# A change to a kernel

A Trainium2 kernel in Tile for eight cores. Each change is traced through the code before it is run; then its result is given, and at the end why.

## The inputs

From the reference program:

~~~python
D_MODEL = 1024
BATCH = 1
SEQ = 512
DEPTH = 1
CHUNK = 64
MIX_WIDTH = D_MODEL
CONV_W = MIX_WIDTH // 2
LRU_W = MIX_WIDTH - CONV_W
N_CONV_HEADS = 8
N_LRU_HEADS = 8
CONV_HD = CONV_W // N_CONV_HEADS
LRU_HD = LRU_W // N_LRU_HEADS
SHORT_CONV_K = 3
LRU_CONV_K = 4
LRU_C = 8.0
N_IN = 3 * CONV_W + 2 * LRU_W
PEER_HEADS = 8
PEER_TOPK = 16
N_KEYS = 128
N_EXPERTS = N_KEYS * N_KEYS
PEER_DK = 128
PEER_DK_HALF = PEER_DK // 2
PEER_BLOCK = 128
EPS = 1e-6
kernel_name = "hybrid_conv_rglru_peer_adaln_block"
_drawn_inputs = setup_float32
def setup_float32(seed: int = 0) -> dict:
    key = jax.random.key(0)
    ks = jax.random.split(key, 24)
    f32 = jnp.float32
    L = DEPTH
    def nrm(k, shape, scale):
        return jax.random.normal(k, shape, f32) * scale
    a8 = jax.random.uniform(ks[13], (L, N_LRU_HEADS, LRU_HD), f32, 0.9, 0.999)
    a_base = a8 ** (1.0 / LRU_C)
    lru_lambda = jnp.log(a_base) - jnp.log1p(-a_base)
    return {
        "x": nrm(ks[0], (BATCH, SEQ, D_MODEL), 1.0),
        "c": nrm(ks[1], (BATCH, D_MODEL), 1.0),
        "w_ada": nrm(ks[2], (L, D_MODEL, 6 * D_MODEL), 0.5 * D_MODEL ** -0.5),
        "b_ada": nrm(ks[3], (L, 6 * D_MODEL), 0.02),
        "norm1_g": 1.0 + nrm(ks[4], (L, D_MODEL), 0.02),
        "w_in": nrm(ks[5], (L, D_MODEL, N_IN), D_MODEL ** -0.5),
        "conv_a_w": nrm(ks[6], (L, SHORT_CONV_K, CONV_W), SHORT_CONV_K ** -0.5),
        "conv_b_w": nrm(ks[7], (L, LRU_CONV_K, LRU_W), LRU_CONV_K ** -0.5),
        "conv_b_b": nrm(ks[8], (L, LRU_W), 0.02),
        "w_r": nrm(ks[9], (L, N_LRU_HEADS, LRU_HD, LRU_HD), LRU_HD ** -0.5),
        "b_r": nrm(ks[10], (L, N_LRU_HEADS, LRU_HD), 0.02),
        "w_i": nrm(ks[11], (L, N_LRU_HEADS, LRU_HD, LRU_HD), LRU_HD ** -0.5),
        "b_i": nrm(ks[12], (L, N_LRU_HEADS, LRU_HD), 0.02),
        "lru_lambda": lru_lambda,
        "gn_a": 1.0 + nrm(ks[14], (L, CONV_W), 0.02),
        "gn_b": 1.0 + nrm(ks[15], (L, LRU_W), 0.02),
        "w_out": nrm(ks[16], (L, MIX_WIDTH, D_MODEL), MIX_WIDTH ** -0.5),
        "norm2_g": 1.0 + nrm(ks[17], (L, D_MODEL), 0.02),
        "w_q": nrm(ks[18], (L, D_MODEL, PEER_HEADS * PEER_DK), D_MODEL ** -0.5),
        "sub_keys": nrm(ks[19], (L, PEER_HEADS, 2, N_KEYS, PEER_DK_HALF), PEER_DK_HALF ** -0.5),
        "expert_u": nrm(ks[20], (L, N_EXPERTS, D_MODEL), D_MODEL ** -0.5),
        "expert_v": nrm(ks[21], (L, N_EXPERTS, D_MODEL), PEER_HEADS ** -0.5),
        "final_g": 1.0 + nrm(ks[22], (D_MODEL,), 0.02),
    }
def setup_float32(seed=0):
    import zlib
    import numpy as np
    out = dict(_drawn_inputs(seed))
    spreads = {}
    factors = {'norm1_g': 5.495,
     'conv_b_b': 3.281,
     'b_r': 53.912,
     'b_i': 48.931,
     'gn_a': 22.112,
     'gn_b': 53.321,
     'norm2_g': 29.417,
     'final_g': 22.299}
    for name, (base, spread) in spreads.items():
        noise = np.random.default_rng([zlib.crc32(name.encode()), seed]).standard_normal(out[name].shape)
        drawn = base * np.exp(spread * noise) if base else spread * noise
        out[name] = __import__('jax').numpy.asarray(drawn.astype(out[name].dtype))
    for name, factor in factors.items():
        out[name] = (out[name] * factor).astype(out[name].dtype)
    return out
def setup_inputs():
    return {k: jnp.asarray(v).astype(jnp.bfloat16) for k, v in setup_float32(0).items()}
~~~

## The kernel

This version passes the check below. Parts that the changes do not touch are left out, as marked.

~~~python
from concourse import mybir
import concourse.bass as bass
from concourse.masks import make_identity
ALL = ("core_a", "core_b", "hbm")
GROUPS = [list(range(8))]
BF = mybir.dt.bfloat16
HF = mybir.dt.float16
F32 = mybir.dt.float32
I32 = mybir.dt.int32
ACT = mybir.ActivationFunctionType
OP = mybir.AluOpType
AX = mybir.AxisListType
EPS = 1e-6
NEG = -3.0e38
def input_shard_spec():
    return {
        "w_ada": (None, None, ALL),
        "b_ada": (None, ALL),
        "conv_a_w": (None, None, ALL),
        "conv_b_w": (None, None, ALL),
        "conv_b_b": (None, ALL),
        "w_r": (None, ALL, None, None),
# ... lines 23 to 29 left out
def kernel(tc, ins, outs):
    nc = tc.nc
    V, S, T, G = nc.vector, nc.scalar, nc.tensor, nc.gpsimd
    def coll(dst, src, stream=None, **kw):
        with tc.collective(replica_groups=GROUPS, shared_outs=[dst], sems=1, stream=stream) as cc:
            (r,) = cc.sems
            inc = cc.remote_dma_broadcast_einops(dst, src, remote_sem=r, **kw)
            cc.wait_inc(r, inc, acquire=[dst])
    pid = nc.sync.partition_id()
    with tc.sbuf_pool(name="const", bufs=1) as cp, \
# ... lines 40 to 42 left out
        def pa(shape, dt):
            return pp.tile(shape, dt, tag="a", bufs=2, name="psa")
        def pb(shape, dt):
            return pp.tile(shape, dt, tag="b", bufs=2, name="psb")
        def pc(shape, dt):
            return pp.tile(shape, dt, tag="c", bufs=4, name="psc")
        def pu2(shape, dt):
            return pp.tile(shape, dt, tag="u", bufs=2, name="psu")
        idf = cp.tile([128, 128], F32, name="idf")
        make_identity(nc, idf[:])
        with tc.sbuf_pool(name="front", bufs=1) as fp:
            crow = fp.tile([9, 128], BF, name="crow")
# ... lines 55 to 57 left out
            rowsA = fp.tile([32, 128], BF, name="rowsA")
            V.memset(rowsA[:], 0.0)
            rowsB = fp.tile([16, 128], BF, name="rowsB")
            wri = fp.tile([128, 2, 64], BF, name="wri")
            cbr = fp.tile([128, 64], BF, name="cbr")
            fgrow = cp.tile([8, 128], BF, name="fgrow")
# ... lines 64 to 80 left out
            def depend(late, early):
                tc.add_manual_dep(late.ins, early.ins.name,
                                  mybir.DependencyInfo(mybir.DependencyClass.Sync, mybir.DependencyReason.DATA), reason="throttle")
            def bulk(out, in_, window=5):
                d = nc.sync.dma_start(out=out, in_=in_)
                for gd in gates_on:
                    depend(d, gd)
                if len(queue) >= window:
                    tc.add_manual_dep(d.ins, queue[-window].ins.name,
                                      mybir.DependencyInfo(mybir.DependencyClass.Sync, mybir.DependencyReason.DATA), reason="throttle")
                queue.append(d)
                return d
            xt = fp.tile([128, 4, 1024], BF, name="xt")
            def loadx(lo):
                for tt in lo:
                    bulk(xt[:, tt, :], ins["x"][0, tt * 128:(tt + 1) * 128, :])
            wada = wp.tile([128, 8, 768], BF, tag="w16", bufs=2, name="wada")
            for k in range(8):
                bulk(wada[:, k, :], ins["w_ada"][0, k * 128:(k + 1) * 128, :])
            win = fp.tile([128, 8, 5, 64], BF, name="win")
            secs = (1, 3, 2, 4, 0)
            def loadw(slot):
                bulk(win[:, :, slot, :], ins["w_in"][0, :, bass.ds(pid * 64 + secs[slot] * 512, 64)].rearrange("(k p) c -> p k c", p=128))
# ... lines 104 to 106 left out
            def uvtile(nm):
                return wp.tile([128, 1024], BF, tag="uv", bufs=16, name=nm)
            us = []
            xown = fp.tile([128, 2, 256], BF, name="xown")
            def loadu(n, win_=5):
                for i in range(len(us), n):
                    u = uvtile("u")
                    bulk(u[:], ins["expert_u"][0, i * 128:(i + 1) * 128, :], win_)
                    us.append(u)
            keys = fp.tile([128, 4, 2, 2, 64], BF, name="keys")
            wq = wp.tile([128, 8, 1024], BF, tag="w16", bufs=2, name="wq")
            def loadug(lo, hi, gate):
                for i in range(lo, hi):
                    u = uvtile("u")
                    depend(bulk(u[:], ins["expert_u"][0, i * 128:(i + 1) * 128, :], 3), gate)
                    us.append(u)
            def loadwq(lo, hi, gate):
                for k in range(lo, hi):
                    d = bulk(wq[:, k, :], ins["w_q"][0, k * 128:(k + 1) * 128, :], 3)
                    depend(d, gate)
            idh = cp.tile([128, 128], HF, name="idh")
            idb = cp.tile([128, 128], BF, name="idb")
            epst = cp.tile([128, 1], F32, name="epst")
            V.memset(epst[:], EPS)
            dum = cp.tile([128, 1], F32, name="dum")
            def preload(fn):
                S.activation(dum[:], epst[:], fn)
            preload(ACT.Tanh)
            ones = cp.tile([128, 256], BF, name="ones")
            V.memset(ones[:], 1.0)
            qpad = cp.tile([128, 8, 2, 64], HF, name="qpad")
            V.memset(qpad[:], 0.0)
            cin = fp.tile([128, 515], HF, name="cin")
            L = slice(64, 128)
            C = slice(0, 64)
            V.memset(cin[L, 0:3], 0.0)
            cina = fp.tile([128, 514], HF, name="cina")
# ... lines 144 to 146 left out
            id2 = cp.tile([128, 64], BF, name="id2")
            id4 = cp.tile([128, 32], F32, name="id4")
            pair = cp.tile([128, 4, 32], F32, name="pair")
# ... lines 150 to 153 left out
            def warm(n, tag="u"):
                pw = (pc if tag == "c" else pu2)([128, 256], F32)
                for _ in range(2 * n):
                    T.matmul(pw[:], ones[:, 0:128], ones[:], start=True, stop=True)
# ... lines 158 to 160 left out
            ch = fp.tile([128, 8], F32, name="ch")
            V.tensor_scalar(ch[:], cT[:, 0:8], 0.5, None, OP.mult)
            cth = fp.tile([128, 8], F32, name="cth")
            S.activation(cth[:], cT[:, 0:8], ACT.Tanh, scale=0.5)
            lam = fp.tile([128, 1], F32, name="lam")[L, :]
            V.tensor_copy(lam, cT[L, 8:9])
            sm = fp.tile([128, 10], F32, name="sm")
            V.tensor_scalar(sm[L, 0:1], lam, -1.0, None, OP.mult)
            V.tensor_tensor(sm[L, 1:2], sm[L, 0:1], lam, OP.max)
            cact = fp.tile([128, 8], HF, name="cact")
# ... lines 171 to 175 left out
            mhalf = cp.tile([128, 1], F32, name="mhalf")
# ... lines 177 to 179 left out
            par = cp.tile([128, 32], F32, name="par")
# ... lines 181 to 189 left out
            cbh = fp.tile([128, 1], BF, name="cbh")
# ... lines 191 to 194 left out
            hb = fp.tile([128, 2], F32, name="hb")
            V.tensor_tensor(hb[L, :], hbp[L, :], par[L, 15:17], OP.add)
            V.tensor_scalar(hb[L, :], hb[L, :], 0.5, None, OP.mult)
            wg = fp.tile([128, 4, 2, 64], HF, name="wg")
            dg = fp.tile([128, 4, 64], HF, name="dg")
            da = fp.tile([128, 3, 64], HF, name="da")
            for t in range(4):
                V.tensor_scalar(wg[L, t, :, :], wri[L, :, :], par[L, 17 + t:18 + t], None, OP.mult)
            ss = fp.tile([128, 4], F32, name="ss")
            xn = xt[:].bitcast(HF)
            rs = fp.tile([128, 4], F32, name="rs")
            xnT = fp.tile([128, 8, 512], HF, name="xnT")
            def xsq(tt, eng):
                junk = fp.tile([128, 1024], BF, tag="junk", bufs=2, name="junk")
                if eng is S:
                    S.activation(junk[:], xt[:, tt, :], ACT.Square, accum_out=ss[:, tt:tt + 1])
                else:
                    V.scalar_tensor_tensor(junk[:], xt[:, tt, :], 1.0, xt[:, tt, :], OP.mult, OP.mult, accum_out=ss[:, tt:tt + 1])
            def xscale(tt, r):
                V.tensor_scalar(xn[:, tt, :], xt[:, tt, :], r, None, OP.mult)
            def xtr(tt):
                pt = pc([128, 8, 128], HF)
                for dt in range(8):
                    T.transpose(pt[:, dt, :], xn[:, tt, dt * 128:(dt + 1) * 128], idh[:])
                return pt
            def xev(tt, pt, eng):
                if eng is S:
                    S.activation(xnT[:, :, tt * 128:(tt + 1) * 128], pt[:], ACT.Copy)
                else:
                    V.tensor_copy(xnT[:, :, tt * 128:(tt + 1) * 128], pt[:])
# ... lines 225 to 229 left out
            adaown = fp.tile([128, 6], F32, name="adaown")
            gada = V.tensor_tensor(adaown[:], ps[:], par[:, 0:6], OP.add)
            ada = cp.tile([128, 8, 6], F32, name="ada")
# ... lines 233 to 235 left out
            par2 = cp.tile([128, 16], F32, name="par2")
# ... lines 237 to 252 left out
            wout = wp.tile([128, 8, 1024], BF, tag="w16", bufs=2, name="wout")
# ... lines 254 to 268 left out
            UT = wp.tile([128, 8, 2048], BF, name="UT")
            ucount = [0]
            pend = []
            def ut(tag=None):
                i = ucount[0]
                ucount[0] += 1
                pt = (pc if tag == "c" else pu2)([128, 8, 128], BF)
                for dt in range(8):
                    T.transpose(pt[:, dt, :], us[i][:, dt * 128:(dt + 1) * 128], idb[:])
                pend.append((i, pt))
            def uc(eng):
                i, pt = pend.pop(0)
                if eng is S:
                    S.activation(UT[:, :, i * 128:(i + 1) * 128], pt[:], ACT.Copy)
                else:
                    V.tensor_copy(UT[:, :, i * 128:(i + 1) * 128], pt[:])
            rlast = [None]
            def rsqrt(nm, src, scale, n):
                w = fp.tile([128, 2, n], F32, tag="rw" + nm, bufs=1, name="rw" + nm)
                V.tensor_scalar(w[:, 0, :], src, scale, EPS, OP.mult, OP.add)
                rlast[0] = G.tensor_tensor(w[:, 1, :], w[:, 0, :], mhalf[:].to_broadcast([128, n]), OP.pow)
                return w[:, 1, :]
            act = wp.tile([128, 16, 8, 4, 16], BF, name="act")
            umm = []
            ust = {}
            def uone(h, i):
                n = i % 2
                if n == 0:
                    ust[0] = pc([128, 2, 256], F32)
                pu = ust[0]
                while ucount[0] < min(16, i + 3):
                    ut()
                    uc(S)
                for dt in range(8):
                    mm = T.matmul(pu[:, n, :], UT[:, dt, i * 128:(i + 1) * 128], H[:, h, :, dt, :], start=(dt == 0), stop=(dt == 7))
                umm.append(mm)
                if n == 1:
                    S.activation(act[:, i - 1:i + 1, :, 2 * h:2 * h + 2, :].rearrange("p i r t q -> p i r (t q)"),
                                 pu[:].rearrange("p i (r t) -> p i r t", r=8), ACT.Gelu)
            def uphase(h, lo, hi):
                for i in range(2 * lo, 2 * hi):
                    uone(h, i)
            A1 = cp.tile([128, 8], F32, name="A1")
            V.scalar_tensor_tensor(A1[:], sc1, 1.0, par[:, 6:14], OP.add, OP.mult)
            sh1h = cp.tile([128, 8], HF, name="sh1h")
            wins = fp.tile([128, 8, 5, 64], HF, name="wins")
            V.tensor_copy(sh1h[:], sh1)
            A2 = cp.tile([128, 8], F32, name="A2")
            V.scalar_tensor_tensor(A2[:], sc2, 1.0, par2[:, 0:8], OP.add, OP.mult)
            def wscale(lo):
                for k in range(8):
                    if lo and k in (1, 4, 7):
                        S.activation(wins[:, k, lo:lo + 2, :], win[:, k, lo:lo + 2, :], ACT.Copy, scale=A1[:, k:k + 1])
                    else:
                        V.tensor_scalar(wins[:, k, lo:lo + 2, :], win[:, k, lo:lo + 2, :], A1[:, k:k + 1], None, OP.mult)
            zbp = pa([128, 4], F32)
            def zbias(c, m, w):
                for k in range(8):
                    T.matmul(zbp[0:m, c:c + 1], w(k), sh1h[:, k:k + 1], start=(k == 0), stop=(k == 7))
# ... lines 328 to 331 left out
            zb = fp.tile([128, 4], F32, name="zb")
# ... lines 333 to 339 left out
            HS = (slice(0, 256), slice(256, 512))
            def ft(nm, dt=F32, shape=(128, 512)):
                return fp.tile(list(shape), dt, name=nm)
            Z = slice(0, 256)
# ... lines 344 to 349 left out
            def zmm(h, lo):
                z = pc([128, 256], F32)
                for k in range(8):
                    T.matmul(z[:], wins[:, k, lo:lo + 2, :].rearrange("p a b -> p (a b)"), xnT[:, k, HS[h]], start=(k == 0), stop=(k == 7))
                return z
            def gates_mm(h):
                ri = pc([128, 2, 256], F32)
                for w in range(2):
                    for t in range(4):
                        T.matmul(ri[L, w, :], wg[L, t, w, :], cin[L, 256 * h + t:256 * h + t + 256], start=(t == 0), stop=(t == 3))
                xp = pa([128, 256], F32)
                for t in range(4):
                    T.matmul(xp[L, :], dg[L, t, :], cin[L, 256 * h + t:256 * h + t + 256], start=(t == 0), stop=False)
                T.matmul(xp[L, :], cbr[64:65, :], ones[64:65, :], start=False, stop=True)
                return ri, xp
            def ga_tr(h, ri):
                S.activation(tr[L, Z], ri[L, 0, :], ACT.Tanh, scale=0.5, bias=hb[L, 0:1])
                S.activation(ti[L, Z], ri[L, 1, :], ACT.Tanh, scale=0.5, bias=hb[L, 1:2])
            def ga_av(h):
                S.activation(av[L, Z], tr[L, Z], ACT.Exp, scale=sn, bias=sn)
                S.activation(th[L, Z], tr[L, Z], ACT.Tanh, scale=sp, bias=sp)
            def ga_gt(h):
                S.activation(gt[L, Z], gp[L, Z], ACT.Tanh, scale=0.7978845608028654 * 0.044715)
            def gate_dve(h, xp):
                V.scalar_tensor_tensor(iu[L, Z], ti[L, Z], 1.0, xp[L, :], OP.add, OP.mult)
                V.tensor_tensor(m2[L, Z], av[L, Z], av[L, Z], OP.mult)
                V.scalar_tensor_tensor(m2[L, Z], m2[L, Z], 1.0, th[L, Z], OP.add, OP.mult)
            def ev_cin(h, z1):
                V.tensor_scalar(cin[L, 3 + 256 * h:259 + 256 * h], z1[L, :], zb[L, 0:1], None, OP.add)
            def ev_gc(h, z1):
                S.activation(gc[C, Z], z1[C, :], ACT.Identity, bias=zb[C, 0:1])
            def ev_gr(h, z2):
                V.tensor_scalar(gr[L, Z], z2[L, :], zb[L, 1:2], None, OP.add)
            def ev_sq(h, z2):
                S.activation(gp[L, Z], z2[L, :], ACT.Square, bias=zb[L, 1:2])
            def ev_gp(h):
                V.scalar_tensor_tensor(gp[L, Z], gp[L, Z], 1.0 / 0.044715, gr[L, Z], OP.add, OP.mult)
            def ev_cina(h, z2):
                V.scalar_tensor_tensor(cina[C, 2 + 256 * h:258 + 256 * h], z2[C, :], zb[C, 1:2], gc[C, Z], OP.add, OP.mult)
            def zcmm(h):
                zc = pc([64, 2, 256], F32)
                for k in range(8):
                    T.matmul(zc[:, 0, :], wins[:, k, 4, :], xnT[:, k, HS[h]], start=(k == 0), stop=(k == 7))
                for t in range(3):
                    T.matmul(zc[:, 1, :], da[C, t, :], cina[C, 256 * h + t:256 * h + t + 256], start=(t == 0), stop=(t == 2))
                return zc
            def ev_gt(h):
                return V.scalar_tensor_tensor(gt[L, Z], gt[L, Z], 1.0, gr[L, Z], OP.add, OP.mult)
            def msqrt(h):
                S.activation(m2[L, Z], m2[L, Z], ACT.Sqrt, scale=0.25)
            def ev_z3(h, zc):
                S.activation(z3s[C, Z], zc[:, 0, :], ACT.Identity, bias=zb[C, 2:3])
            def lru_a(h):
                V.tensor_tensor(iu[L, Z], iu[L, Z], m2[L, Z], OP.mult)
            def lru_s(h):
                V.tensor_tensor_scan(hs[L, HS[h]], av[L, Z], iu[L, Z], 0.0 if h == 0 else hs[L, 255:256], OP.mult, OP.add)
            def lru_b(h, zc):
                V.tensor_tensor(Y[C, HS[h]], zc[:, 1, :], z3s[C, Z], OP.mult)
                V.scalar_tensor_tensor(Y[L, HS[h]], hs[L, HS[h]], 0.5, gt[L, Z], OP.mult, OP.mult)
            def ynorm_a(h):
                yt = pa([128, 256], F32)
                for t in range(2):
                    tt = h * 2 + t
                    T.transpose(yt[:, t * 128:(t + 1) * 128], Y[:, tt * 128:(tt + 1) * 128], idf[:])
                return yt
            def ynorm_s(h, yt):
                ysq = fp.tile([128, 256], F32, tag="ysq", bufs=2, name="ysq")
                S.activation(ysq[:], yt[:], ACT.Square)
                return ysq
            def ynorm_r(h, ysq):
                ys = fp.tile([128, 4], F32, tag="ys", bufs=2, name="ys")
                V.tensor_reduce(out=ys[:], in_=ysq[:].rearrange("p (a b) -> p a b", b=64), axis=AX.X, op=OP.add)
                if h == 0:
                    return rsqrt("y", ys[:], 1.0 / 64, 4)
                S.activation(ys[:], ys[:], ACT.Sqrt, scale=1.0 / 64, bias=epst[:])
                return ys[:]
            def ynorm_b(h, yt, rv):
                if h:
                    V.reciprocal(rv, rv)
                g = V.tensor_tensor(yn[:, HS[h]].rearrange("p (a b) -> p a b", b=64), yt[:].rearrange("p (a b) -> p a b", b=64),
                                    rv.unsqueeze(2).to_broadcast([128, 4, 64]), OP.mult)
                coll(yr[:, HS[h]], yn[:, HS[h]], stream="pf"[h], rearrange="R (S p) f -> S (R p) f", sizes=dict(S=8))
                return g
            x1 = ft("x1", F32, (128, 2, 256))
            h2s = [cp.tile([128, 8, 32], HF, name="h2_%d" % h) for h in range(2)]
            H = wp.tile([128, 2, 8, 8, 32], HF, name="H")
            x1F = cp.tile([128, 4, 128], F32, name="x1F")
            def yback(h):
                yT = pa([128, 2, 8, 16], HF)
                for t in range(2):
                    tt = h * 2 + t
                    T.transpose(yT[:, t, :, :].rearrange("p r q -> p (r q)"), yr[:, tt * 128:(tt + 1) * 128], idh[:])
                yTs = fp.tile([128, 8, 2, 16], HF, name="yTs%d" % h)
                V.tensor_tensor(yTs[:].rearrange("p r t q -> p t r q"), yT[:],
                                par2[:, 8:16].unsqueeze(1).unsqueeze(3).to_broadcast([128, 2, 8, 16]), OP.mult)
                return yTs
            def mix_mm(h, yTs):
                po = pc([128, 256], F32)
                for r in range(8):
                    for qd in range(4):
                        T.matmul(po[qd * 32:(qd + 1) * 32, :], yTs[:, r, :, :].rearrange("p t q -> p (t q)"),
                                 wout[:, r, qd * 256:(qd + 1) * 256], start=(r == 0), stop=(r == 7), skip_group_check=True,
                                 tile_position=(0, qd * 32))
                return po
            def mix_x(h, po):
                V.tensor_tensor(x1[:, h, :], po[:], g1b[:], OP.mult)
                V.tensor_tensor(x1[:, h, :], x1[:, h, :], xown[:, h, :], OP.add)
            def mix_s(h):
                s2 = fp.tile([128, 1], F32, name="s2_%d" % h)
                jk2 = fp.tile([128, 256], BF, tag="jk2", bufs=1, name="jk2")
                S.activation(jk2[:], x1[:, h, :], ACT.Square, accum_out=s2[:])
                return s2
            def norm2(h, s2):
                sps = pa([128, 1], F32)
                T.matmul(sps[:], pair[:].rearrange("p a b -> p (a b)"), s2[:], start=True, stop=True)
                return sps
            def norm2r(h, sps):
                if h == 0:
                    r2 = fp.tile([128, 1], F32, name="r2")
                    S.activation(r2[:], sps[:], ACT.Sqrt, scale=1.0 / 1024, bias=epst[:])
                    V.reciprocal(r2[:], r2[:])
                    return r2[:]
                return rsqrt("n", sps[:], 1.0 / 1024, 1)
            def norm2b(h, r2):
                xn2 = fp.tile([128, 256], HF, tag="xn2", bufs=2, name="xn2")
                V.tensor_scalar(xn2[:], x1[:, h, :], r2, None, OP.mult)
                return xn2
            def h2_t(h, xn2):
                pT = pa([128, 2, 4, 32], HF)
                for j in range(2):
                    T.transpose(pT[:, j, :, :].rearrange("p a b -> p (a b)"), xn2[:, j * 128:(j + 1) * 128], idh[:])
                return pT
            def h2_e(h, pT):
                hv = fp.tile([128, 4, 2, 32], F32, tag="hv", bufs=1, name="hv")
                V.tensor_tensor(hv[:], pT[:].rearrange("p j a b -> p a j b"),
                                A2[:].rearrange("p (a j) -> p a j", j=2).unsqueeze(3).to_broadcast([128, 4, 2, 32]), OP.mult)
                g = V.tensor_tensor(h2s[h][:], hv[:].rearrange("p a j b -> p (a j) b"), sh2.unsqueeze(2).to_broadcast([128, 8, 32]), OP.add)
                coll(H[:, h, :, :, :].rearrange("p r d t -> p r (d t)"), h2s[h][:].rearrange("p d t -> p (d t)"), stream="pf"[h], repeat="R p f -> S p R f")
                return g
            z1a = zmm(0, 0)
            ev_cin(0, z1a)
            ev_gc(0, z1a)
            z2a = zmm(0, 2)
            zbias(1, 128, lambda k: win[:, k, 2:4, :].rearrange("p a b -> p (a b)"))
            zbias(2, 64, lambda k: win[:, k, 4, :])
            xsq(3, S)
            ri0, xp0 = gates_mm(0)
            xsq(2, V)
            V.tensor_copy(zb[:, 1:2], zbp[:, 1:2])
            V.tensor_copy(zb[0:64, 2:3], zbp[0:64, 2:3])
            ev_sq(0, z2a)
            for t in range(1, 4):
                V.tensor_scalar(da[C, t - 1, :], idf[C, 0:64], par[C, 17 + t:18 + t], None, OP.mult)
            ut()
            rsw = rsqrt("x", ss[:, 2:4], 1.0 / 1024, 2)
            rsgate = rlast[0]
            gpid = nc.gpsimd.partition_id()
            def xown_load(hh):
                for qd in range(4):
                    for t2 in range(2):
                        depend(G.dma_start(out=xown[qd * 32 + t2 * 16:qd * 32 + t2 * 16 + 16, hh, :],
                                    in_=ins["x"][0, bass.ds(gpid * 16 + (hh * 2 + t2) * 128, 16), qd * 256:(qd + 1) * 256]), rsgate)
            xown_load(0)
            ev_gr(0, z2a)
            ev_gp(0)
            ev_cina(0, z2a)
            ga_tr(0, ri0)
            ga_av(0)
            ga_gt(0)
            xscale(2, rsw[:, 0:1])
            xscale(3, rsw[:, 1:2])
            zc0 = zcmm(0)
            pt2 = xtr(2)
            pt3 = xtr(3)
            gate_dve(0, xp0)
            ev_gt(0)
            uc(V)
            xev(2, pt2, V)
            msqrt(0)
            ev_z3(0, zc0)
            xev(3, pt3, S)
            preload(ACT.Tanh)
            ut()
            ut()
            z1b = zmm(1, 0)
            lru_a(0)
            lru_s(0)
            lru_b(0, zc0)
            yt0 = ynorm_a(0)
            z2b = zmm(1, 2)
            uc(V)
            ev_cin(1, z1b)
            ysq0 = ynorm_s(0, yt0)
            ev_gc(1, z1b)
            rv0 = ynorm_r(0, ysq0)
            uc(V)
            ri1, xp1 = gates_mm(1)
            ev_gr(1, z2b)
            ev_sq(1, z2b)
            gy0 = ynorm_b(0, yt0, rv0)
            ev_gp(1)
            ev_cina(1, z2b)
            ga_tr(1, ri1)
            ga_av(1)
            ga_gt(1)
            zc1 = zcmm(1)
            loadug(8, 13, gy0)
            gate_dve(1, xp1)
            rsgate = ev_gt(1)
            xown_load(1)
            yT0 = yback(0)
            msqrt(1)
            ev_z3(1, zc1)
            gps = pc([128, 256], F32)
            for j in range(2):
                for qd in range(4):
                    T.matmul(gps[qd * 32:(qd + 1) * 32, j * 128:(j + 1) * 128], g1c[:, qd * 2 + j:qd * 2 + j + 1].to_broadcast([128, 32]),
                             idf[:], start=True, stop=True, skip_group_check=True, tile_position=(0, qd * 32))
            S.activation(g1b[:], gps[:], ACT.Copy)
            lru_a(1)
            po0 = mix_mm(0, yT0)
            keyT = cp.tile([128, 8, 128], BF, name="keyT")
            kp = pc([128, 8, 128], BF)
            kv = keys[:].rearrange("n a c h d -> n (a c) (h d)")
            for s in range(8):
                T.transpose(kp[:, s, :], kv[:, s, :], idb[:])
            ut()
            mix_x(0, po0)
            s20 = mix_s(0)
            lru_s(1)
            V.tensor_tensor(Y[C, HS[1]], zc1[:, 1, :], z3s[C, Z], OP.mult)
            sps0 = norm2(0, s20)
            r20 = norm2r(0, sps0)
            S.activation(keyT[:], kp[:], ACT.Copy)
            ut()
            xn20 = norm2b(0, r20)
            V.scalar_tensor_tensor(Y[L, HS[1]], hs[L, HS[1]], 0.5, gt[L, Z], OP.mult, OP.mult)
            pT0 = h2_t(0, xn20)
            ut('c')
            yt1 = ynorm_a(1)
            gh0 = h2_e(0, pT0)
            ysq1 = ynorm_s(1, yt1)
            uc(S)
            rv1 = ynorm_r(1, ysq1)
            ut("c")
            ut()
            uc(S)
            preload(ACT.Gelu)
            gy1 = ynorm_b(1, yt1, rv1)
            loadwq(0, 8, gy1)
            uc(V)
            ut("c")
            ut("c")
            ut()
            uc(V)
            uc(V)
            uone(0, 0)
            uc(V)
            uc(S)
            uc(S)
            yT1 = yback(1)
            uone(0, 1)
            po1 = mix_mm(1, yT1)
            mix_x(1, po1)
            s21 = mix_s(1)
            ut()
            uone(0, 2)
            uc(V)
            sps1 = norm2(1, s21)
            r21 = norm2r(1, sps1)
            uone(0, 3)
            xn21 = norm2b(1, r21)
            pT1 = h2_t(1, xn21)
            gh1 = h2_e(1, pT1)
            loadug(13, 16, gh1)
            uone(0, 4)
            blk = cp.tile([128, 8, 16], F32, name="blk")
            oneh8 = cp.tile([8, 8, 16], F32, name="oneh8")
            gFs = cp.tile([128, 2, 128], F32, name="gFs")
            g2row = cp.tile([8, 128], F32, name="g2row")
            fgr = cp.tile([8, 128], F32, name="fgr")
            iotan = cp.tile([128, 128], I32, name="iotan")
            G.iota(iotan[:], pattern=[[1, 128]], base=0, channel_multiplier=0)
            iotab = cp.tile([128, 128], BF, name="iotab")
            iotax = cp.tile([128, 16, 64], BF, name="iotax")
            G.tensor_copy(iotax[:], iotan[:, 0:16].unsqueeze(2).to_broadcast([128, 16, 64]))
            code = cp.tile([128, 54], I32, name="code")
            G.iota(code[:, 0:16], pattern=[[1, 16]], base=0, channel_multiplier=0)
            G.iota(code[:, 16:24], pattern=[[1, 8]], base=16, channel_multiplier=0)
            G.iota(code[:, 24:34], pattern=[[16, 2], [1, 5]], base=32, channel_multiplier=0)
            G.iota(code[:, 34:46], pattern=[[16, 4], [1, 3]], base=64, channel_multiplier=0)
            G.iota(code[:, 46:54], pattern=[[16, 8]], base=128, channel_multiplier=0)
            selw = cp.tile([128, 240], BF, name="selw")
            G.memset(selw[:], 0.0)
            mask2 = cp.tile([128, 2], BF, name="mask2")
            G.memset(mask2[:], 0.0)
            G.memset(mask2[0:64, 0:1], 1.0)
            G.memset(mask2[64:128, 1:2], 1.0)
            qps = [pa([128, 8, 64], F32) for _ in range(2)]
            for k in range(8):
                for hh in range(2):
                    for h in range(2):
                        c0 = hh * 64 + h * 32
                        T.matmul(qps[hh][c0:c0 + 32, :, :].rearrange("p a b -> p (a b)"), h2s[h][:, k, :], wq[:, k, hh * 512:(hh + 1) * 512],
                                 start=(k == 0), stop=(k == 7), skip_group_check=True, tile_position=(0, c0))
            V.tensor_copy(iotab[:], iotan[:])
            V.tensor_copy(qpad[0:64, :, 0, :], qps[0][0:64, :, :])
            S.activation(qpad[64:128, :, 1, :], qps[1][64:128, :, :], ACT.Copy)
            uone(0, 5)
            qTs = [pa([128, 4, 128], HF) for _ in range(2)]
            for s in range(8):
                T.transpose(qTs[s // 4][:, s % 4, :], qpad[:, s, :, :].rearrange("p a b -> p (a b)"), idh[:])
            qbd = cp.tile([128, 8, 128], HF, name="qbd")
            V.tensor_copy(qbd[:, 0:4, :], qTs[0][:])
            V.tensor_copy(qbd[:, 4:8, :], qTs[1][:])
            uone(0, 6)
        with tc.sbuf_pool(name="back", bufs=1, reuse_waits="tile") as bp:
            vs = []
            vdma = []
            for i in range(16):
                v = uvtile("v")
                d = nc.sync.dma_start(out=v[:], in_=ins["expert_v"][0, i * 128:(i + 1) * 128, :])
                if i == 0:
                    depend(d, umm[0])
                vs.append(v)
                vdma.append(d)
            pk = bp.tile([128, 8, 128], F32, name="pk")
            for half in range(2):
                sc = pa([128, 4, 128], F32)
                for s4 in range(4):
                    s = half * 4 + s4
                    T.matmul(sc[:, s4, :], qbd[:, s, :], keyT[:, s, :], start=True, stop=True)
                V.scalar_tensor_tensor(pk[:, half * 4:half * 4 + 4, :].bitcast(I32), sc[:].bitcast(I32), ~0x7F,
                                       iotan[:].unsqueeze(1).to_broadcast([128, 4, 128]), OP.bitwise_and, OP.bitwise_or)
            top = bp.tile([128, 8, 16], F32, name="top")
            def topk(dst, src, shape, tag, segs):
                for s0 in range(0, segs, 2):
                    tmp = {}
                    for s in (s0, s0 + 1):
                        V.max(dst[:, s, 0:8], src[:, s, :])
                    for s in (s0, s0 + 1):
                        tmp[s] = bp.tile(shape, F32, tag=tag, bufs=2, name=tag)
                        V.match_replace(tmp[s][:], dst[:, s, 0:8], src[:, s, :], NEG)
                    for s in (s0, s0 + 1):
                        V.max(dst[:, s, 8:16], tmp[s][:])
            topk(top, pk, [128, 128], "pk2", 8)
            tv = bp.tile([128, 4, 2, 16], F32, name="tv")
            V.tensor_scalar(tv[:].bitcast(I32).rearrange("p a b c -> p (a b c)"), top[:].bitcast(I32).rearrange("p a b -> p (a b)"), ~0x7F, None, OP.bitwise_and)
            tii = bp.tile([128, 128], I32, name="tii")
            V.tensor_scalar(tii[:], top[:].bitcast(I32).rearrange("p a b -> p (a b)"), 0x7F, None, OP.bitwise_and)
            tib = bp.tile([128, 4, 2, 16], BF, name="tib")
            V.tensor_copy(tib[:].rearrange("p a b c -> p (a b c)"), tii[:])
            tibt = bp.tile([128, 16, 128], BF, tag="oa", bufs=2, name="tibt")
            tibx = tibt[:].rearrange("p a b -> p (a b)").rearrange("p (w r s) -> p w r s", w=2, r=16)
            cand = bp.tile([128, 4, 54], F32, name="cand")
            va, vb = tv[:, :, 0, :], tv[:, :, 1, :]
            V.tensor_tensor(cand[:, :, 0:16], vb, va[:, :, 0:1].to_broadcast([128, 4, 16]), OP.add)
            V.tensor_tensor(cand[:, :, 16:24], vb[:, :, 0:8], va[:, :, 1:2].to_broadcast([128, 4, 8]), OP.add)
            V.tensor_tensor(cand[:, :, 24:34].rearrange("p a (r q) -> p a r q", q=5), vb[:, :, 0:5].unsqueeze(2).to_broadcast([128, 4, 2, 5]),
                            va[:, :, 2:4].unsqueeze(3).to_broadcast([128, 4, 2, 5]), OP.add)
            V.tensor_tensor(cand[:, :, 34:46].rearrange("p a (r q) -> p a r q", q=3), vb[:, :, 0:3].unsqueeze(2).to_broadcast([128, 4, 4, 3]),
                            va[:, :, 4:8].unsqueeze(3).to_broadcast([128, 4, 4, 3]), OP.add)
            V.tensor_tensor(cand[:, :, 46:54], va[:, :, 8:16], vb[:, :, 0:1].to_broadcast([128, 4, 8]), OP.add)
            cpk = bp.tile([128, 4, 54], F32, name="cpk")
            V.scalar_tensor_tensor(cpk[:].bitcast(I32), cand[:].bitcast(I32), ~0xFF,
                                   code[:].unsqueeze(1).to_broadcast([128, 4, 54]), OP.bitwise_and, OP.bitwise_or)
            best = bp.tile([128, 4, 16], F32, name="best")
            topk(best, cpk, [128, 54], "cpk2", 4)
            bi = best[:].bitcast(I32).rearrange("p a b -> p (a b)")
            bv = bp.tile([128, 4, 16], F32, name="bv")
            V.tensor_scalar(bv[:].bitcast(I32).rearrange("p a b -> p (a b)"), bi, ~0xFF, None, OP.bitwise_and)
            be = bp.tile([128, 4, 16], F32, name="be")
            V.tensor_tensor(be[:], bv[:], bv[:, :, 0:1].to_broadcast([128, 4, 16]), OP.subtract)
            uone(0, 7)
            uone(0, 8)
            uone(0, 9)
            uone(0, 10)
            uone(0, 11)
            uone(0, 12)
            for w in range(1):
                S.activation(tibx[:, w, :, :].rearrange("p r (a s) -> p a r s", a=4),
                             tib[:, :, w, :].unsqueeze(3).to_broadcast([128, 4, 16, 16]), ACT.Copy)
            uone(0, 13)
            for w in range(1, 2):
                S.activation(tibx[:, w, :, :].rearrange("p r (a s) -> p a r s", a=4),
                             tib[:, :, w, :].unsqueeze(3).to_broadcast([128, 4, 16, 16]), ACT.Copy)
            S.activation(be[:], be[:], ACT.Exp)
            val = bp.tile([128, 3, 64], BF, name="val")
            rq = bp.tile([128, 2, 64], I32, name="rq")
            V.tensor_scalar(rq[:, 0, :], bi, 4, 15, OP.logical_shift_right, OP.bitwise_and)
            V.tensor_scalar(rq[:, 1, :], bi, 15, None, OP.bitwise_and)
            rqb = bp.tile([128, 2, 64], BF, name="rqb")
            V.tensor_copy(rqb[:], rq[:])
            oht = bp.tile([128, 16, 128], BF, tag="ob", bufs=2, name="oht")
            ohv = oht[:].rearrange("p a b -> p (a b)").rearrange("p (w r s) -> p w r s", w=2, r=16)
            ohs = [ohv[:, w, :, :] for w in range(2)]
            for w in range(2):
                V.tensor_tensor(ohs[w], rqb[:, w, :].unsqueeze(1).to_broadcast([128, 16, 64]), iotax[:], OP.is_equal)
            for w in range(2):
                V.tensor_tensor(ohs[w], ohs[w], tibx[:, w, :, :], OP.mult)
            with nc.allow_low_precision("one-hot sums are exact"):
                for w in range(2):
                    for n in (8, 4, 2):
                        V.tensor_tensor(ohs[w][:, 0:n, :], ohs[w][:, 0:n, :], ohs[w][:, n:2 * n, :], OP.add)
                    V.tensor_tensor(val[:, w, :], ohs[w][:, 0, :], ohs[w][:, 1, :], OP.add)
            bs = bp.tile([128, 4], F32, name="bs")
            V.tensor_reduce(out=bs[:], in_=be[:], axis=AX.X, op=OP.add)
            V.reciprocal(bs[:], bs[:])
            V.tensor_tensor(val[:, 2, :].rearrange("p (a b) -> p a b", a=4), be[:], bs[:].unsqueeze(2).to_broadcast([128, 4, 16]), OP.mult)
            vpad = bp.tile([128, 3, 2, 64], BF, name="vpad")
            for w in range(3):
                V.tensor_tensor(vpad[:, w, :, :], val[:, w, :].unsqueeze(1).to_broadcast([128, 2, 64]),
                                mask2[:].unsqueeze(2).to_broadcast([128, 2, 64]), OP.mult)
            uphase(0, 7, 8)
            uphase(1, 0, 2)
            uone(1, 4)
            sp3 = pa([128, 3, 64], F32)
            for w in range(3):
                T.matmul(sp3[:, w, :], vpad[:, w, :, :].rearrange("p a b -> p (a b)"), id2[:], start=True, stop=True)
            sel = bp.tile([128, 3, 64], F32, name="sel")
            V.tensor_copy(sel[:], sp3[:])
            selb = bp.tile([128, 64], BF, name="selb")
            V.tensor_copy(selb[:], sel[:, 1, :])
            GGs = [None] * 4
            gst = {}
            def onehots(tt):
                oa = bp.tile([128, 16, 128], BF, tag="oa", bufs=2, name="oa")
                ob = bp.tile([128, 16, 128], BF, tag="ob", bufs=2, name="ob")
                gs = bp.tile([128, 8, 16, 16], BF, tag="gs", bufs=2, name="gs")
                gst[tt] = (oa, ob, gs)
                for q8 in range(2):
                    t0 = tt * 16 + q8 * 8
                    if not (tt == 0 and q8 == 0):
                        G.tensor_tensor(ob[:, q8 * 8:(q8 + 1) * 8, :], iotab[:].unsqueeze(1).to_broadcast([128, 8, 128]),
                                        selb[:, t0:t0 + 8].unsqueeze(2).to_broadcast([128, 8, 128]), OP.subtract)
            def gates(tt, q4):
                oa, ob, gs = gst[tt]
                if tt == 0 and q4 < 2:
                    for p in range(q4 * 4, q4 * 4 + 4):
                        V.tensor_scalar(ob[:, p, :], iotab[:], sel[:, 1, p:p + 1], None, OP.is_equal)
                elif q4 % 2 == 0:
                    o8 = ob[:, q4 * 4:q4 * 4 + 8, :]
                    V.tensor_scalar(o8, o8, 0.0, None, OP.is_equal)
                pg = pu2([128, 4, 128], F32)
                for q in range(4):
                    p = q4 * 4 + q
                    t = tt * 16 + p
                    V.tensor_scalar(oa[:, p, :], iotab[:], sel[:, 0, t:t + 1], sel[:, 2, t:t + 1], OP.is_equal, OP.mult)
                    T.matmul(pg[:, q, :], ob[:, p, :], oa[:, p, :], start=True, stop=True)
                dst = gs[:, :, :, q4 * 4:(q4 + 1) * 4].rearrange("p s i q -> p q (s i)")
                S.activation(dst, pg[:], ACT.Copy)
                if q4 == 3:
                    GG = bp.tile([128, 8, 16, 16], BF, tag="GG", bufs=2, name="GG")
                    coll(GG[:].rearrange("p r i q -> p r (i q)"), gs[:].rearrange("p r i q -> p r (i q)"), rearrange="R p S f -> S p R f")
                    GGs[tt] = GG
            onehots(0)
            uone(1, 5)
            uone(1, 6)
            gates(0, 0)
            uone(1, 7)
            uone(1, 8)
            gates(0, 1)
            onehots(1)
            uone(1, 9)
            gates(0, 2)
            uone(1, 10)
            gates(0, 3)
            uone(1, 11)
            gates(1, 0)
            uone(1, 12)
            gates(1, 1)
            G.tensor_copy(oneh8[:], idf[0:8, 0:8].unsqueeze(2).to_broadcast([8, 8, 16]))
# ... lines 822 to 824 left out
            g2h = cp.tile([8, 128], BF, name="g2h")
            S.activation(g2h[:], fps[:], ACT.Copy)
            g2d = nc.dram_tensor("g2d", [8, 128], BF)
            g2w = nc.sync.dma_start(out=g2d[:, :], in_=g2h[:])
            g2b = bp.tile([128, 1024], BF, name="g2b")
            depend(nc.sync.dma_start(out=g2b[:], in_=g2d[:, :].flatten().unsqueeze(0).to_broadcast([128, 1024])), g2w)
            S.activation(fgr[:], fgrow[:], ACT.Copy)
            uone(1, 13)
            gF = pc([128, 2, 128], F32)
            T.matmul(gF[:, 0, :], oneh8[:].rearrange("a b c -> a (b c)"), g2row[:], start=True, stop=True)
# ... lines 835 to 841 left out
            gates(1, 2)
            uone(1, 14)
            gates(1, 3)
            uone(1, 15)
            with nc.allow_low_precision("one-hot sums are exact"):
                V.tensor_reduce(out=selw[:, 112:128], in_=idf[:].rearrange("a (r p) -> a p r", p=16), axis=AX.X, op=OP.add)
            V.tensor_copy(blk[:], selw[:, 112:128].unsqueeze(1).to_broadcast([128, 8, 16]))
            def mkcoef(tt):
                coef = bp.tile([128, 16, 8, 16], BF, tag="coef", bufs=2, name="coef")
                V.tensor_tensor(coef[:], act[:, :, :, tt, :], GGs[tt][:].rearrange("p r i q -> p i r q"), OP.mult)
                return coef
            prts = {}
            fst = {}
            def fin_x(tt):
                pf = pa([128, 128], F32)
                T.matmul(pf[:], idf[:], x1F[:, tt, :], start=True, stop=False, skip_group_check=True)
                fst[tt] = pf
            def fin_a(tt):
# ... lines 860 to 868 left out
                else:
                    xf = bp.tile([128, 128], F32, tag="xf", bufs=2, name="xf")
                    V.tensor_tensor(xf[:], pf[:], gFs[:, 0, :], OP.mult)
                    V.tensor_tensor(xf[:], xf[:], x1F[:, tt, :], OP.add)
                jk = bp.tile([128, 128], F32, tag="jk", bufs=2, name="jk")
                sf = bp.tile([128, 1], F32, tag="sf", bufs=2, name="sf")
                fo = S.activation(jk[:], xf[:], ACT.Square, accum_out=sf[:])
                fst[tt] = (xf, sf, fo)
            def fin_b(tt):
# ... lines 878 to 880 left out
                rf = bp.tile([128, 1], F32, tag="rf", bufs=2, name="rf")
                S.activation(rf[:], pr[:], ACT.Sqrt, scale=1.0 / 1024, bias=epst[:])
                V.reciprocal(rf[:], rf[:])
                of = bp.tile([128, 128], BF, tag="of", bufs=2, name="of")
                fo = V.scalar_tensor_tensor(of[:], xf[:], rf[:], gFs[:, 1, :], OP.mult, OP.mult)
                og = bp.tile([128, 1024], BF, tag="og", bufs=2, name="og")
# ... lines 887 to 890 left out
            def fin_o(tt):
                return nc.sync.dma_start(out=outs[0][0, tt * 128:(tt + 1) * 128, :], in_=ogs[tt][:])
            def send(part, pv, hf):
                c = slice(hf * 512, hf * 512 + 512)
                (V.tensor_copy if hf == 0 else (lambda o, i_: S.activation(o, i_, ACT.Copy)))(part[:, c], pv[hf][:])
            def mmv(dst, coef, i, c0, c1):
                T.matmul(dst, coef[:, i, :, :].rearrange("p r q -> p (r q)"), vs[i][:, c0:c1], start=(i == 0), stop=(i == 15))
            coef = mkcoef(0)
            for tt in range(3):
                pv = [pc([128, 512], F32) for _ in range(2)]
                part = bp.tile([128, 1024], BF, tag="part", bufs=2, name="part")
                prt = bp.tile([128, 1024], BF, tag="prt", bufs=2, name="prt")
# ... lines 903 to 922 left out
            part = bp.tile([128, 1024], BF, tag="part", bufs=2, name="part")
            prt = bp.tile([128, 1024], BF, tag="prt", bufs=2, name="prt")
# ... lines 925 to 941 left out
~~~

## The check

Each version is built for the chip and then run in the instruction-level simulator with its race detector on. The run must end, and the outputs must be finite and agree with the reference within bounds. A version can fail by a data race, a semaphore race, a deadlock, NaN or inf, wrong values, a read of memory that it has not written, or a refusal by the build. The simulator fills memory that was never written with NaN and refuses most reads of bytes that still belong to an earlier tile. Tile gives a tile its slot at its first write; tiles of one tag take their slots in the order in which the code first writes them, while other ready work may be reordered; a deadlock over slots is found when the kernel is built. The race detector takes semaphore waits and drains, with what follows from them, as order. Queue order serves between TensorE's matmuls and transposes, except in the row-tile case below; on another engine it does not order a compute instruction's write after an earlier compute instruction's read, whatever the distance. It also counts as data races, when nothing orders them, two engines on one PSUM bank and 32-partition quadrant, reads included; two matmuls from different row tiles of one tiling mode into one bank and quadrant; and two Pool instructions in which different Q7 cores both read or both write the same 16 partitions, the cores being counted from each operand's start partition. A wait on an engine's compute instruction covers its earlier compute instructions. Most reads of SBUF or PSUM bytes last written under another tensor's name are refused, padding included.

## Change 1, to the kernel above

~~~diff
--- before.py
+++ after.py
@@ -588,9 +588,11 @@
             ut('c')
             yt1 = ynorm_a(1)
             gh0 = h2_e(0, pT0)
+            uc(S)
             ysq1 = ynorm_s(1, yt1)
-            uc(S)
             rv1 = ynorm_r(1, ysq1)
+            ut()
+            uc(V)
             ut("c")
             ut()
             uc(S)
@@ -598,12 +600,10 @@
             gy1 = ynorm_b(1, yt1, rv1)
             loadwq(0, 8, gy1)
             uc(V)
-            ut("c")
+            uone(0, 0)
+            uc(V)
             ut("c")
             ut()
-            uc(V)
-            uc(V)
-            uone(0, 0)
             uc(V)
             uc(S)
             uc(S)
~~~

### Trace

1. Hunks, in order.
- First hunk: one `uc(S)` moves ahead of `ysq1 = ynorm_s(1, yt1)`. A new `ut()` (tag "u", 2 slots) and `uc(V)` follow `rv1`.
- Second hunk: after the `uc(V)` behind `loadwq`, one `ut("c")` goes (tag "c", 4 slots). `uone(0, 0)` and a `uc(V)` move up, and two `uc(V)` plus the old `uone(0, 0)` go from below `ut()`.
- Touched: the FIFO `pend`, `ucount`, `us`, `UT`, PSUM tags "u" and "c", and `H[:, 0]`.

2. Does the FIFO still balance? Counting the printed calls, i=0,1,2 are transposed and popped early, then i=3 (u), 4 (u) and 5 (c) are pending when `gh0` is traced.
- Old: ut 6c, 7u, 8c, 9c, 10u, with eight `uc` calls popping 3 to 10.
- New: `uc(S)` pops 3; `ut()` makes 6u; `uc(V)` pops 4; `ut("c")` makes 7c; `ut()` makes 8u; `uc(S)` pops 5; after `loadwq`, `uc(V)` pops 6; `uone(0, 0)`; `uc(V)` pops 7; then 9c and 10u; `uc(V)`, `uc(S)`, `uc(S)` pop 8, 9, 10.
- That is five `ut` and eight `uc` both ways, ending with `ucount` 11 and `pend` empty. The pop never meets an empty list.

3. Can tag "u" deadlock with two slots? First writes run 3, 4, 6, 8, 10.
- Tile 6 needs 3's slot, read last by the moved `uc(S)`, traced earlier.
- Tile 8 needs 4's slot, freed by the new `uc(V)`, traced earlier.
- Tile 10 needs 6's slot, freed by the `uc(V)` after `loadwq`, also earlier.
- Later, i=11 takes 8's slot, popped before it. Each release precedes the request in code order, so no cycle closes here.

4. Does tag "c" fit in four? The order is gps, po0, kp, 5, 7, pu(0,0), 9, po1, pu(0,2), pu(0,4).
- 5 takes gps's slot, read by the `g1b` copy. 7 takes po0's, read by `mix_x(0, po0)`. pu(0,0) takes zc1's, read last by the product into `Y[C, HS[1]]`. 9 takes kp's, read by the `keyT` copy.
- po1 takes 5's, freed by the third `uc` of the new list. pu(0,2) takes 7's, freed by the `uc(V)` after `uone(0, 0)`.
- pu(0,4) takes 9's, freed by the `uc(S)` that pops 9. Every freeing read stands earlier in the code.

5. Does `uone(0, 0)` now read something unwritten? It reads `UT` block 0, written by the first `uc(V)`, and `H[:, 0]`, written by the collective in `h2_e(0, pT0)`, both traced before it. Its loop test is `ucount[0] < min(16, 3)`, with `ucount` at 9, so it adds no transpose. `uone(0, 1)` sees 11 against 4. Block 0 is unaffected by the later `UT` writes to blocks 7 to 10.

6. Can TensorE, waiting on `H` earlier than before, hold up what `H` needs? Transposes 9 and 10 now stand behind it. `gh0` needs `pT0`, `A2` and `sh2`; none comes from 9 or 10. On the other cores the same code sends h=0 before any of these matmuls. Nor does `gy1`, which gates `wq`, need them: it needs `yt1` and `rv1`, traced above. Closed by that order.

7. Is `us[8]` present for transpose 8, now ahead of `gy1`? `loadug(8, 13, gy0)` stands far above, gated by `gy0`, not by `gy1`, so its DMA does not await the later `wq` loads. Blocks 6, 7, 9 and 10 likewise lie below 13. `loadug(13, 16, gh1)` still follows i=11. The loads of 0 to 7 are in lines left out, but the indices reached are unchanged.

8. Bank rules and accumulation. A [128, 8, 128] BF tile is 2048 bytes and pu [128, 2, 256] F32 is 2048 bytes, one bank each, so the moved copies on VectorE and ScalarE share a bank with a new transpose only where its tile takes the copied tile's slot, as 6 takes 3's and 8 takes 4's, and there the slot passes on only after the copy. In pu, column half 0 finishes at `stop=(dt == 7)` before half 1 begins; the Trainium skill's PSUM page says the second start clears bits and keeps data, so half 0 survives. Engine choice changes only for which tile is copied; both engines may read PSUM and write SBUF.

9. Other neighbours: `ysq1` now follows a copy of tile 3 on ScalarE, which waits only on a transpose traced earlier. `depend(d, umm[0])` still names the last matmul of `uone(0, 0)`. The `ys` Sqrt and the reciprocal keep their order around the new `uc(V)`, which touches `UT` only.

10. Weighing: no fault was found. The riskiest access is tile 8 on tag "u", closed by the new `uc(V)` that pops 4 ahead of it. The earlier wait for `H` is closed by `gh0` being independent of the moved work. The forecast is that the version passes.

Verdict before the run: it passes the check (chance of passing: 95 in 100).

### Result

The version passed the check.

## Why change 1 passed

A near version read memory that it had not written, or went out of bounds:

~~~text
concourse.bass_interp.WorkerFailure: Worker process crashed during simulation: 1 (exit code 1), 2 (exit code 1), 3 (exit code 1), 4 (exit code 1), 5 (exit code 1), 6 (exit code 1), 7 (exit code 1), 8 (exit code 1)
Worker 1 raised RuntimeError: Attempt to read data for sbuf tensor UT_385 (id: 59) accessed memory that's uninitialized
(The other workers' errors are in this exception's `raised`, and on stderr.)
~~~

From that version to this one:

~~~diff
--- before.py
+++ after.py
@@ -607,4 +607,5 @@
             uc(V)
             uc(S)
+            uc(S)
             yT1 = yback(1)
             uone(0, 1)
~~~

`pend` is a FIFO and each `uc` pops exactly one block into `UT`, so the change is safe only if it keeps as many `uc` as `ut`. From the point where 3, 4 and 5 are pending, the new order has five `ut` and eight `uc`; the last `uc(S)` pops block 10 and empties `pend`. The code decides this.

The near version lacks one `uc(S)` before `yT1 = yback(1)`. By the code, block 10 then stays pending, and the `uc(V)` after `uone(0, 2)` pops 10 instead of 11. In `uone`, each `ut()` followed by `uc(S)` keeps that lag: at `i` = 10 it transposes 12 and copies 11, and at `i` = 13 it transposes 15 and copies 14. `while ucount[0] < min(16, i + 3)` then adds nothing. Block 15 is never copied, and `uone(0, 15)`, in `uphase(0, 7, 8)`, reads it. The message names only `UT_385` as uninitialized, so block 15 is the likely place. Blocks 0 to 14 are each copied before their read.

Slots hold too: on tag "u" the new `uc(V)` frees tile 4 before tile 8 is first written.

On a chip. No chip run of this version is shown, and a pass in the simulator leaves that open.

The trace in hindsight. Step 2 decided it: its five `ut`, eight `uc` and pops of 3 to 10 recount correctly, with `ucount` 11. The slot order in step 3, the order of first writes in step 4 and the test in step 5 (9 against 3, then 11 against 4) also recount. Step 2 counted printed calls only, and step 7 left the loads of blocks 0 to 7 to lines left out. The pass settles, for the simulator, the doubts about slots, the earlier wait for `H` and the arrival of `us[8]`. The trace did not say what a missing pop would cause, namely a lag that surfaces only at block 15.

To carry over. When transposes and FIFO evacuations are reordered, count pushes and pops and number the block each pop takes; a missing pop here can stay hidden until the last block is read.
